# A change to a kernel

A Trainium2 kernel in raw Bass. Each change is traced through the code before it is run; then its result is given, and at the end why.

## The inputs

From the reference program:

~~~python
D_MODEL = 1024
BATCH = 1
SEQ = 1024
DEPTH = 1
DEC_BATCH = 1
DEC_SEQ = 32
PAST_LEN = 1024
CHUNK = 64
N_META = 16
HEAD_DIM = 64
FOX_HEADS = 8
SB_HEADS = 8
FOX_WIDTH = FOX_HEADS * HEAD_DIM
SB_WIDTH = SB_HEADS * HEAD_DIM
Q_BLOCK = 128
NORM_EPS = 1e-6
MASK_VALUE = -1e30
PEER_HEADS = 8
PEER_N_KEYS = 128
PEER_N_EXPERTS = PEER_N_KEYS * PEER_N_KEYS
PEER_DK = 256
PEER_HALF = PEER_DK // 2
PEER_TOPK = 16
PEER_BLOCK = 256
IN_SIZES = (FOX_WIDTH, FOX_WIDTH, FOX_WIDTH, FOX_HEADS, SB_WIDTH, SB_WIDTH, SB_WIDTH, D_MODEL, D_MODEL)
IN_WIDTH = sum(IN_SIZES)
SPLIT_POINTS = tuple(int(s) for s in np.cumsum(IN_SIZES)[:-1])
kernel_name = "gated_fox_stickbreak_peer_stream_step"
_drawn_inputs = setup_inputs
def setup_inputs(seed: int = 0) -> dict:
    key = jax.random.key(seed)
    ks = jax.random.split(key, 24)
    nrm = lambda k, shape, s=1.0: jax.random.normal(k, shape, jnp.float32) * s
    cache_len = N_META + PAST_LEN
    return {
        "x_prompt": nrm(ks[0], (BATCH, SEQ, D_MODEL)),
        "x_sample": nrm(ks[1], (DEC_BATCH, DEC_SEQ, D_MODEL)),
        "cache_fox_k": nrm(ks[2], (DEPTH, DEC_BATCH, cache_len, FOX_HEADS, HEAD_DIM)),
        "cache_fox_v": nrm(ks[3], (DEPTH, DEC_BATCH, cache_len, FOX_HEADS, HEAD_DIM)),
        "cache_fox_logf": jax.nn.log_sigmoid(2.0 + nrm(ks[4], (DEPTH, DEC_BATCH, cache_len, FOX_HEADS), 0.5)),
        "cache_sb_k": nrm(ks[5], (DEPTH, DEC_BATCH, cache_len, SB_HEADS, HEAD_DIM)),
        "cache_sb_v": nrm(ks[6], (DEPTH, DEC_BATCH, cache_len, SB_HEADS, HEAD_DIM)),
        "meta_tokens": nrm(ks[7], (N_META, D_MODEL)),
        "norm_mix": 1.0 + nrm(ks[8], (DEPTH, D_MODEL), 0.02),
        "w_in": nrm(ks[9], (DEPTH, D_MODEL, IN_WIDTH), D_MODEL ** -0.5),
        "b_forget": 2.0 + nrm(ks[10], (DEPTH, FOX_HEADS), 0.1),
        "fox_q_norm": 1.0 + nrm(ks[11], (DEPTH, HEAD_DIM), 0.02),
        "fox_k_norm": 1.0 + nrm(ks[12], (DEPTH, HEAD_DIM), 0.02),
        "w_o_fox": nrm(ks[13], (DEPTH, FOX_WIDTH, D_MODEL), FOX_WIDTH ** -0.5),
        "w_o_sb": nrm(ks[14], (DEPTH, SB_WIDTH, D_MODEL), SB_WIDTH ** -0.5),
        "w_out": nrm(ks[15], (DEPTH, D_MODEL, D_MODEL), D_MODEL ** -0.5),
        "norm_ffn": 1.0 + nrm(ks[16], (DEPTH, D_MODEL), 0.02),
        "w_peer_q": nrm(ks[17], (DEPTH, D_MODEL, PEER_HEADS * PEER_DK), D_MODEL ** -0.5),
        "peer_sub_keys_1": nrm(ks[18], (DEPTH, PEER_N_KEYS, PEER_HALF), PEER_HALF ** -0.5),
        "peer_sub_keys_2": nrm(ks[19], (DEPTH, PEER_N_KEYS, PEER_HALF), PEER_HALF ** -0.5),
        "expert_u": nrm(ks[20], (DEPTH, PEER_N_EXPERTS, D_MODEL), D_MODEL ** -0.5),
        "expert_v": nrm(ks[21], (DEPTH, PEER_N_EXPERTS, D_MODEL), PEER_HEADS ** -0.5),
    }
def setup_inputs(seed=0):
    import zlib
    import numpy as np
    out = dict(_drawn_inputs(seed))
    spreads = {}
    factors = {'cache_fox_logf': 74.27,
     'norm_mix': 2.693,
     'fox_q_norm': 5.33,
     'fox_k_norm': 3.129,
     'norm_ffn': 4.852}
    for name, (base, spread) in spreads.items():
        noise = np.random.default_rng([zlib.crc32(name.encode()), seed]).standard_normal(out[name].shape)
        drawn = base * np.exp(spread * noise) if base else spread * noise
        out[name] = __import__('jax').numpy.asarray(drawn.astype(out[name].dtype))
    for name, factor in factors.items():
        out[name] = (out[name] * factor).astype(out[name].dtype)
    return out
~~~

## The kernel

This version passes the check below. Parts that the changes do not touch are left out, as marked.

~~~python
from contextlib import ExitStack
import concourse.bass as bass
from concourse import mybir
F32 = mybir.dt.float32
F32R = mybir.dt.float32r
BF16 = mybir.dt.bfloat16
U32 = mybir.dt.uint32
ALU = mybir.AluOpType
ACT = mybir.ActivationFunctionType
AX = mybir.AxisListType
P = 128
D = 1024
KD = D // P
HEADS = 8
DH = 64
# ... lines 16 to 18 left out
NS = 32
# ... lines 20 to 24 left out
SAMPLES = TILES - 1
EPS = 1e-6
MASK = -1e30
KINDS = 2
BANK = 512
# ... lines 30 to 32 left out
PAIRS = HEADS // 2
PW = 2 * DH
LOT = 4
NU = 10
ND = 4
# ... lines 38 to 45 left out
def first_row(t):
    return t * P
def query_rows(t):
    return P if t != SAMPLES else NS
# ... lines 50 to 80 left out
class Projections:
    def __init__(self):
# ... lines 83 to 87 left out
        for g, tiles in enumerate(NEW):
            for c in range(COLS):
                for ti, t in enumerate(tiles):
                    staged += 1
                    self.staged[g, c, ti] = staged
                    slot = self.slot(g, c, ti)
# ... lines 94 to 111 left out
    def slot(self, g, c, ti):
# ... lines 113 to 124 left out
def turn_groups(t):
    blocks = key_blocks(t)
    return [blocks[i:i + 4] for i in range(0, len(blocks), 4)]
class Plan:
    def __init__(self):
        self.units, self.pairs, self.cks = [], [], []
        self.first, self.end, self.first_pair = [], [], []
        for g, subs in enumerate(WAVES):
            self.first_pair.append(len(self.pairs))
            self.first.append(len(self.units))
            for sub in subs:
                for hp in range(PAIRS):
                    for hh in range(2):
                        for t in sub:
                            ti = sum(subs, ()).index(t)
                            for k in range(KINDS):
                                self.units.append((g, len(self.pairs), len(self.cks), hp, hh, t, ti, t - sub[0], k))
                        self.cks.append((g, sub, hp * 2 + hh))
                    self.pairs.append((g, sub, hp))
# ... lines 144 to 166 left out
        for i, (g, sub, hp) in enumerate(self.pairs):
            total[i % 2] += 16 * (12 if sub[0] == SAMPLES else 8)
            self.pair_loaded.append(total[i % 2])
        self.tiles = [sum(subs, ()) for subs in WAVES]
# ... lines 171 to 191 left out
def merge_steps(tiles):
    steps = [("outputs",), ("y", 0), ("y", 1), ("merged",), ("h", 0), ("h", 1), ("norm",), ("turned",)]
    picks = [(hp, ti) for hp in range(PAIRS) for ti in range(len(tiles))]
# ... lines 195 to 206 left out
def stream(nc, io, dram, keep, consts):
# ... lines 208 to 210 left out
    ident, ident_b, masks, iota16 = consts["ident"], consts["ident_b"], consts["masks"], consts["iota16"]
# ... lines 212 to 214 left out
    with ExitStack() as ctx:
        sb = lambda n, s, d=F32: ctx.enter_context(nc.sbuf_tensor(n, s, d))
        sem = lambda n: ctx.enter_context(nc.semaphore(n))
        uv = [sb(f"uv{i}", [P, 2, D]) for i in range(NU)]
        nr = [sb(f"nr{i}", [P, D]) for i in range(3)]
        held = [sb(f"held{i}", [P, D]) for i in range(2)]
        diag = [sb(f"diag{i}", [P, P]) for i in range(ND)]
        rows_u = sb("rows_u", [P, 4, NK], U32)
        gw = sb("gw", [P, 4, NK])
        dots = [sb(f"dots{i}", [P, LOT]) for i in range(2)]
        gel = [sb(f"gel{i}", [P, LOT]) for i in range(2)]
# ... lines 226 to 232 stand in the diff
        sel = sb("sel", [P, NS])
        stat = sb("stat", [P, 2, 4])
        st = sb("st", [P, 4])
        ones = sb("ones", [P, 1])
        g_mix = sb("g_mix", [P, KD])
        gam = sb("gam", [P, 2, DH])
# ... lines 239 to 254 left out
        at[0] = ARENA - KINDS * (KS + 10 * PW + 2 * P)
        kt0 = [carve(KS) for _ in range(KINDS)]
        vt0 = [carve(10, PW) for _ in range(KINDS)]
        qt0 = [carve(2 * P) for _ in range(KINDS)]
        at[0] = 0
        kt = [[kt0[k], carve(KS)] for k in range(KINDS)]
        vt = [[vt0[k], carve(10, PW)] for k in range(KINDS)]
        qt = [[qt0[k], carve(2 * P)] for k in range(KINDS)]
        ck = [carve(KS) for _ in range(3)]
        prob = [[carve(KS) for _ in range(2)] for _ in range(KINDS)]
        low = [carve(KS) for _ in range(2)]
        probt = [carve(10, P) for _ in range(2)]
# ... lines 267 to 269 left out
        gate = [carve(KINDS, D) for _ in range(2)]
        ot = carve(KD, 2 * P)
# ... lines 272 to 279 left out
        n2t = ot
# ... lines 281 to 283 left out
        at[0] = gates_at + KINDS * D
# ... lines 285 to 288 left out
        xt = ot
# ... lines 290 to 296 left out
        assert at[0] <= gates_at + 2 * KINDS * D
        at[0] = gates_at + 2 * KINDS * D + KD * 2 * P
        lt = carve(1 + 3 * P)[0:HEADS]
        tst += [carve(BANK)]
        xt_third = carve(KD, P)
        stage += [carve(BANK) for _ in range(2)]
        assert at[0] <= ARENA - KINDS * (KS + 10 * PW + 2 * P)
        tst += [xh[0][:, 0:BANK]]
        ct = xh[1][0:HEADS, 0:1 + 3 * P]
        xr = xh + [arena[:, ARENA - D:ARENA]]
        ls, cs = carve(KS)[0:HEADS], carve(KS)[0:HEADS]
# ... lines 308 to 314 stand in the diff
        xt_in, xg_ready = sem("xt_in"), sem("xg_ready")
        xr_in = [sem(f"xr_in{i}") for i in range(ABREAST)]
        rows_sq, ms_ready, rt_ready, rstd_ready = sem("rows_sq"), sem("ms_ready"), sem("rt_ready"), sem("rstd_ready")
        proj_ready, staged = sem("proj_ready"), sem("staged")
        hms, hrt, normed = sem("hms"), sem("hrt"), sem("normed")
        col_turned, col_turned_out = sem("col_turned"), sem("col_turned_out")
        s_stored = [sem(f"s_stored{i}") for i in range(2 * ABREAST)]
# ... lines 322 to 330 left out
        piece_taken = [sem(f"piece_taken{k}") for k in range(KINDS)]
        minimum, magnitude, exponent = sem("minimum"), sem("magnitude"), sem("exponent")
        probs, inverted = sem("probs"), sem("inverted")
        turned, turned_out = sem("turned_b"), sem("turned_b_out")
        summed_up, o_out = sem("summed_up"), sem("o_out")
        gates_in = [sem(f"gates_in{i}") for i in range(2)]
        x_in = [sem(f"x_in_m{i}") for i in range(2)]
# ... lines 338 to 340 left out
        o_turned, ot_out = sem("o_turned"), sem("ot_out")
        y_ready, merged = sem("y_ready"), sem("merged")
# ... lines 343 to 372 left out
        def banks_before(g):
            return PAIRS * plan.tiles[g][0]
# ... lines 375 to 382 left out
        def wait_chunk_used(eng, n):
# ... lines 384 to 398 left out
            elif c < 4:
                eng.wait_ge(y_ready, 2 * first + (c // 2 + 1) * nt)
            else:
                eng.wait_ge(h_ready, 2 * first + (c // 2 - 1) * nt)
        with nc.Block() as block:
            @block.sync
            def _(sp):
                def load_pair(i):
                    g, sub, hp = plan.pairs[i]
                    if i >= 2:
                        sp.wait_ge(summed_up, plan.pair_last[i - 2] + 1)
                    rows = slice(hp * PW, (hp + 1) * PW)
                    t0, n = sub[0], len(sub)
                    for k, (q, key, v_p, v_s, key_past, v_past) in enumerate((
                            (dram["q_fox"], dram["k_fox"], io["fv_p"], io["fv_s"], io["cache_fox_k_t"], io["cache_fox_v"]),
# ... lines 414 to 436 left out
                def load_chunk(g, c):
                    n = chunk_no(g, 2 * COLS + c)
                    wait_chunk_used(sp, n - NW)
                    sp.dma_start(wring[n % NW], io["w_stream"][c]).then_inc(chunk_in[n % NW], 16)
                def load_half(g, c):
# ... lines 442 to 444 left out
                    src = io["w_main"][c % 2 * 4 * P:(c % 2 + 1) * 4 * P, c // 2 * BANK:(c // 2 + 1) * BANK]
                    sp.dma_start(wring[n % NW].rearrange("p (k n) -> p k n", k=4),
                                 src.rearrange("(k p) n -> p k n", p=P)).then_inc(chunk_in[n % NW], 16)
                def pack_samples():
# ... lines 449 to 451 left out
                    for i in range(4):
                        part, cols = slice(i * NS, (i + 1) * NS), slice(i * NS, (i + 1) * NS)
# ... lines 454 to 457 left out
                def load_rows(g):
                    if g:
                        sp.wait_ge(q_ready, wave_heads(g))
                    for ti, t in enumerate(NEW[g][:2]):
                        r = rows_of(t)
                        sp.dma_start(xt[:, :, ti * P:ti * P + r],
                                     io["x_t"][:, first_row(t):first_row(t) + r].rearrange("(k p) n -> p k n", p=P)).then_inc(xt_in, 16)
                    if g:
                        sp.wait_ge(h_stored, 16 * plan.tiles[g][0])
                    for ti, t in enumerate(NEW[g]):
                        r = rows_of(t)
                        sp.dma_start(xr[ti][0:r], io["x"][first_row(t):first_row(t) + r, :]).then_inc(xr_in[ti], 16)
                def store_forget(g):
                    sp.wait_ge(logf_ready, g + 1)
                    for ti, t in enumerate(NEW[g]):
                        store_rows(sp, (io["logf_p"], io["logf_s"]), logf[:, ti, :], t, v_stored)
# ... lines 474 to 480 left out
                def project(g):
                    if not g:
                        sp.dma_start(g_mix[:], io["norm_mix"]).then_inc(small_in, 16)
                        sp.dma_start(gam[:, 0, :], io["fox_q_norm"].partition_broadcast(P)).then_inc(small_in, 16)
                        sp.dma_start(gam[:, 1, :], io["fox_k_norm"].partition_broadcast(P)).then_inc(small_in, 16)
                        sp.dma_start(bf[:], io["b_forget"].partition_broadcast(P)).then_inc(small_in, 16)
                        sp.dma_start(wff[:], io["w_ff"].rearrange("(k p) n -> p k n", p=P)).then_inc(small_in, 16)
                        sp.dma_start(ls[:, 0:PAST], io["cache_logf_t"]).then_inc(small_in, 16)
# ... lines 489 to 494 left out
                    sp.dma_start(xt_third[:, :, 0:rows_of(t)],
                                 io["x_t"][:, first_row(t):first_row(t) + rows_of(t)].rearrange("(k p) n -> p k n", p=P)).then_inc(xt_in, 16)
                    if not g:
                        for i, name in enumerate(("sub_keys_1_t", "sub_keys_2_t")):
                            sp.dma_start(skt[:, i, :], io[name]).then_inc(sk_in, 16)
                    for c in range(COLS):
# ... lines 501 to 505 left out
                        if c == 7 and g:
                            for i in range(NT):
                                sp.wait_ge(t_stored[i], proj.all_t[g][i])
                            for ti in range(len(NEW[g])):
                                sp.wait_ge(s_stored[proj.slot(g, 4, ti)], proj.s_stored[g, 4, ti])
                                sp.wait_ge(s_stored[proj.slot(g, 5, ti)], proj.s_stored[g, 5, ti])
# ... lines 512 to 519 left out
                for g, tiles in enumerate(plan.tiles):
# ... lines 521 to 525 left out
                    for i, pair in enumerate(plan.pairs):
                        if pair[0] == g:
                            if g == 0 or not NEW[g] or i != plan.first_pair[g]:
                                load_pair(i)
                            load_ck(2 * i)
                            load_ck(2 * i + 1)
                    sp.wait_ge(o_out, plan.end[g])
                    for c in range(NW):
                        load_chunk(g, c)
# ... lines 535 to 546 stand in the diff
                    for ti, t in enumerate(tiles):
                        r = query_rows(t)
                        sp.wait_ge(h_added, 2 * tiles[0] + len(tiles) + ti + 1)
                        sp.dma_start(dram["h"][first_row(t):first_row(t) + r, :], xh[ti][0:r]).then_inc(h_stored, 16)
                    for c in range(8 + NW, CHUNKS):
                        load_chunk(g, c)
                    sp.wait_ge(h_stored, 16 * (tiles[-1] + 1))
                pack_samples()
            @block.gpsimd
            def _(pool):
                def gather(k):
# ... lines 558 to 562 left out
                    pool.indirect_dma_start(out=uv[k % NU][:].rearrange("p a n -> p (a n)"), out_offset=None,
                                            in_=io["expert_uv"][:, :],
                                            in_offset=bass.IndirectOffsetOnAxis(ap=slot_index(k), axis=0)
                                            ).then_inc(uv_in[k % NU], 16)
                def store_tile(t):
                    r = query_rows(t)
                    pool.wait_ge(ended, t + 1)
                    at = t * P
                    dst = io["y_p"][at:at + P, :] if t != SAMPLES else io["y_s"]
                    pool.dma_start(dst, held[t % 2][0:r]).then_inc(y_stored, 16)
                def load_tile(t):
                    r = query_rows(t)
# ... lines 575 to 580 left out
                    pool.dma_start(held[t % 2][0:r], dram["h"][first_row(t):first_row(t) + r, :]).then_inc(h_in, 16)
# ... lines 582 to 595 left out
            def _(pe):
                def scores(n):
                    g, pair, cki, hp, hh, t, ti, tj, k = plan.units[n]
                    r, w = query_rows(t), keys_of(t)
                    diag_at = w - r
                    half = slice(hh * DH, (hh + 1) * DH)
                    pe.wait_ge(pair_in[pair % 2], plan.pair_loaded[pair])
                    for m, c0, c1 in plan.pieces[n]:
# ... lines 604 to 607 left out
                        mm = nc.tensor.matmul(pb[0:r, m % 3, 0:c1 - c0], qt[k][pair % 2][half, tj * P:tj * P + r],
                                              kt[k][pair % 2][half, c0:c1], start=True, stop=not masked)
                        if masked:
                            m0 = max(diag_at, c0)
                            mm = nc.tensor.matmul(pb[0:r, m % 3, m0 - c0:c1 - c0], ident_b[:, 0:r],
                                                  masks[:, k, m0 - diag_at:c1 - diag_at], start=False, stop=True)
                        mm.then_inc(scored, 1)
                def turn(n, group):
                    g, pair, cki, hp, hh, t, ti, tj, k = plan.units[n]
                    r = query_rows(t)
                    i, blocks = plan.turns[n][group]
# ... lines 619 to 621 left out
                        pe.wait_ge(turned_out, i - 1)
                    for j, (slot, c0, w) in enumerate(blocks):
                        mm = nc.tensor.transpose(pb[0:w, 3 + i % 2, j * P:j * P + r], prob[k][plan.kind_no[n] % 2][0:r, c0:c0 + w],
                                                 ident[0:r, 0:r])
                    mm.then_inc(turned, 1)
                def values(n):
# ... lines 628 to 640 stand in the diff
                    for k in range(b * LOT, (b + 1) * LOT):
                        if plan.on_dve(k):
                            continue
                        n = pe_slots[k]
                        first, last = pe_slots[t * NK], pe_slots[slots_to(t)] - 1
                        if n == first and t:
# ... lines 647 to 649 left out
                        for c in range(2):
                            mm = nc.tensor.matmul(pv[:, c * BANK:(c + 1) * BANK], diag[n % ND][:],
                                                  uv[k % NU][:, 1, c * BANK:(c + 1) * BANK], start=n == first, stop=n == last)
                        mm.then_inc(valued, 1)
                def fold():
                    pe.wait_ge(sel_made, 1)
                    pe.wait_ge(closed, 1)
                    for c in range(2):
                        mm = nc.tensor.matmul(pv[0:NS, c * BANK:(c + 1) * BANK], sel[:], held[SAMPLES % 2][:, c * BANK:(c + 1) * BANK],
                                              start=True, stop=True)
                    mm.then_inc(folded, 1)
# ... lines 661 to 676 left out
                def merge(g):
                    tiles = plan.tiles[g]
                    nt = len(tiles)
                    width = sum(query_rows(t) for t in tiles)
                    chunk = lambda c: chunk_no(g, 2 * COLS + c)
                    def turn_outputs():
# ... lines 683 to 693 stand in the diff
                        for k in range(KINDS):
                            n = chunk(c * 2 + k)
                            pe.wait_ge(chunk_in[n % NW], 16 * (n // NW + 1))
                            for ti, t in enumerate(tiles):
                                r = query_rows(t)
# ... lines 699 to 705 stand in the diff
                            if k == 0:
                                mm.then_inc(chunk_used, 1)
                    def turn_merged():
                        for ti, t in enumerate(tiles):
                            r = query_rows(t)
                            pe.wait_ge(merged, 2 * tiles[0] + nt + ti + 1)
                            if ti:
                                pe.wait_ge(mt_out, t)
                            for f in range(KD):
                                mm = nc.tensor.transpose(pturn[:, f, 0:r], gate[ti][0:r, 0, f * P:(f + 1) * P], ident[0:r, 0:r])
                            mm.then_inc(m_turned, 1)
                    def project_merged(c):
                        pe.wait_ge(mt_out, tiles[-1] + 1)
                        for half in range(2):
                            n = chunk(4 + c * 2 + half)
                            pe.wait_ge(chunk_in[n % NW], 16 * (n // NW + 1))
                            for ti, t in enumerate(tiles):
                                r = query_rows(t)
                                for f in range(4):
                                    mm = nc.tensor.matmul(pb[0:r, ti * 2 + c, :], mt[:, half * 4 + f, ti * P:ti * P + r],
                                                          wring[n % NW][:, f * BANK:(f + 1) * BANK],
                                                          start=half == 0 and f == 0, stop=half == 1 and f == 3)
                                if half:
                                    mm.then_inc(h_ready, 1)
                            if half == 0:
                                mm.then_inc(chunk_used, 1)
                    def turn_normed():
                        for ti, t in enumerate(tiles):
                            r = query_rows(t)
# ... lines 735 to 737 left out
                            for f in range(KD):
                                mm = nc.tensor.transpose(pturn[:, f, 0:r], nr[t % 3][0:r, f * P:(f + 1) * P], ident[0:r, 0:r])
                            mm.then_inc(n_turned, 1)
                    def queries(h):
# ... lines 742 to 747 left out
                        for half in range(2):
                            for f in range(KD):
                                mm = nc.tensor.matmul(pb[:, 4 + h % 2, half * 2 * P:half * 2 * P + width],
                                                      wring[n % NW][:, (f * 2 + half) * P:(f * 2 + half + 1) * P], n2t[:, f, 0:width],
                                                      start=f == 0, stop=f == KD - 1)
                        mm.then_inc(q_ready, 1)
                    def scores_of(h):
                        pe.wait_ge(q_out, wave_heads(g) + h + 1)
                        for ti, t in enumerate(tiles):
                            r = query_rows(t)
# ... lines 758 to 760 left out
                            for half in range(2):
                                mm = nc.tensor.matmul(pb[0:r, i % 4, (h % 2 * 2 + half) * P:(h % 2 * 2 + half + 1) * P],
                                                      qh[h % 2][:, half, ti * P:ti * P + r], skt[:, half, :], start=True, stop=True)
                            if h % 2:
                                mm.then_inc(s_ready, 1)
                        if h % 2 == 0:
                            mm.then_inc(s_made, 1)
# ... lines 768 to 786 left out
                def project(g):
                    tiles = NEW[g]
                    def forget():
                        for ti, t in enumerate(tiles):
                            for k in range(KD):
                                mm = nc.tensor.matmul(pf[0:rows_of(t), ti * HEADS:(ti + 1) * HEADS], x_turned(ti, k, rows_of(t)),
                                                      wff[:, k, :], start=k == 0, stop=k == KD - 1)
                        mm.then_inc(ff_ready, 1)
                    def column_half(c, half):
                        n = chunk_no(g, 2 * c + half)
                        pe.wait_ge(chunk_in[n % NW], 16 * (n // NW + 1))
                        w = wring[n % NW].rearrange("p (k n) -> p k n", k=4)
                        for ti, t in enumerate(tiles):
                            r = rows_of(t)
                            if half == 0 and proj.behind(g, c, ti):
                                pe.wait_ge(staged, proj.behind(g, c, ti))
                            for f in range(4):
                                mm = nc.tensor.matmul(pb[0:r, proj.bank(g, c, ti), :], x_turned(ti, half * 4 + f, r), w[:, f, :],
                                                      start=half == 0 and f == 0, stop=half == 1 and f == 3)
                            if half:
                                mm.then_inc(proj_ready, 1)
                        if half == 0:
                            mm.then_inc(chunk_used, 1)
                    def turn_column(c, ti):
# ... lines 811 to 817 left out
                        for f in range(4):
                            mm = nc.tensor.transpose(pt[:, f * P:f * P + r], stage[proj.slot(g, c, ti)][0:r, f * P:(f + 1) * P], ident[0:r, 0:r])
                        mm.then_inc(col_turned, 1)
                    def turn_logs():
                        pe.wait_ge(logf_ready, g + 1)
                        for ti, t in enumerate(tiles):
                            r = rows_of(t)
                            mm = nc.tensor.transpose(pf[0:HEADS, ti * P:ti * P + r], logf[0:r, ti, :], ident[0:r, 0:r])
                        mm.then_inc(lt_ready, 1)
                    def turn_sums():
                        pe.wait_ge(c_ready, g + 2)
                        at = 1 if g else 1 + META
                        for ti, t in enumerate(tiles):
                            src = ct[:, at + ti * P:at + (ti + 1) * P] if t != SAMPLES else cs[:, PAST:KS]
                            mm = nc.tensor.transpose(pf[0:query_rows(t), ti * HEADS:(ti + 1) * HEADS], src, ident[0:HEADS, 0:HEADS])
                        mm.then_inc(cq_ready, 1)
# ... lines 834 to 840 left out
                    for c in range(COLS):
                        for half in range(2):
                            column_half(c, half)
                            if c - 1 in QK:
                                turn_column(c - 1, half)
# ... lines 846 to 869 left out
            def _(act):
                step = Chain(act, act_step)
                def magnitudes(n):
                    g, pair, cki, hp, hh, t, ti, tj, k = plan.units[n]
                    r, w, i = query_rows(t), keys_of(t), plan.kind_no[n]
# ... lines 875 to 881 left out
                    for m, c0, c1 in plan.pieces[n]:
                        act.wait_ge(scored, m + 1)
                        nc.scalar.activation(z[0:r, c0:c1], pb[0:r, m % 3, 0:c1 - c0], ACT.Copy)
                        nc.scalar.activation(mag[0:r, c0:c1], pb[0:r, m % 3, 0:c1 - c0], ACT.Abs).then_inc(piece_taken[1], 1)
                    act.wait_ge(piece_taken[1], plan.taken[plan.pieces[n][-1][0]][1])
                    step(nc.scalar.activation(mag[0:r, 0:w], mag[0:r, 0:w], ACT.Exp, scale=-1.0))
                    nc.scalar.activation(mag[0:r, 0:w], mag[0:r, 0:w], ACT.Ln, bias=1.0).then_inc(magnitude, 1)
                def probabilities(n):
                    g, pair, cki, hp, hh, t, ti, tj, k = plan.units[n]
                    r, w, i = query_rows(t), keys_of(t), plan.kind_no[n]
                    p = prob[k][i % 2][0:r, 0:w]
                    if k == 0:
                        act.wait_ge(minimum, i + 1)
                        nc.scalar.activation(p, p, ACT.Exp, scale=-1.0, bias=stat[0:r, i % 2, 0:1],
                                             accum_out=stat[0:r, i % 2, 1:2]).then_inc(probs, 1)
# ... lines 897 to 899 left out
                def turn_out(n):
                    r = query_rows(plan.units[n][5])
                    if n >= 2:
                        act.wait_ge(summed_up, n - 1)
                    for i, blocks in plan.turns[n]:
                        act.wait_ge(turned, i + 1)
                        whole = [slot for slot, c0, w in blocks if w == P]
                        copies = [(j, slot, w) for j, (slot, c0, w) in enumerate(blocks) if w < P]
                        src = pb[:, 3 + i % 2, :].rearrange("p (j q) -> p j q", q=P)
                        if whole:
                            ins = nc.scalar.activation(probt[n % 2][:, whole[0]:whole[-1] + 1, 0:r], src[:, 0:len(whole), 0:r], ACT.Copy)
                        for j, slot, w in copies:
                            ins = nc.scalar.activation(probt[n % 2][0:w, slot, 0:r], src[0:w, j, 0:r], ACT.Copy)
                        ins.then_inc(turned_out, 1)
# ... lines 914 to 924 stand in the diff
                        if plan.on_dve(k):
                            continue
                        n = pe_slots[k]
                        if n >= ND:
                            act.wait_ge(valued, n - ND + 1)
                        nc.scalar.activation(diag[n % ND][:], ident[:], ACT.Copy,
                                             scale=wgt[b % 2][:, k % LOT:k % LOT + 1]).then_inc(diag_made, 1)
# ... lines 932 to 962 left out
                            if plan.lots.get(("attend", g, s), ()):
                                nc.scalar.preload_act_table_set("natural_log_exp_and_others")
                def merge(g):
                    tiles = plan.tiles[g]
                    width = sum(query_rows(t) for t in tiles)
                    def take_outputs():
# ... lines 969 to 975 stand in the diff
                            act.wait_ge(m_turned, t + 1)
                            nc.scalar.activation(mt[:, :, ti * P:ti * P + r], pturn[:, :, 0:r], ACT.Copy).then_inc(mt_out, 1)
                    def norm():
                        for ti, t in enumerate(tiles):
                            r = query_rows(t)
                            act.wait_ge(h_added, 2 * tiles[0] + len(tiles) + ti + 1)
# ... lines 982 to 984 left out
                            nc.scalar.activation(row, xh[ti][0:r], ACT.Square, accum_out=st[0:r, 0:1]).then_inc(h_sq, 1)
# ... lines 986 to 988 left out
                            nc.scalar.activation(row, xh[ti][0:r], ACT.Copy, scale=st[0:r, 3:4]).then_inc(h_normed, 1)
                    def take_normed():
                        for ti, t in enumerate(tiles):
                            r = query_rows(t)
                            act.wait_ge(n_turned, t + 1)
                            nc.scalar.activation(n2t[:, :, ti * P:ti * P + r], pturn[:, :, 0:r], ACT.Copy).then_inc(n2_out, 1)
                    def take_queries(h):
                        act.wait_ge(q_ready, wave_heads(g) + h + 1)
                        if h >= 2 and h % 2 == 0:
                            act.wait_ge(s_made, g * PAIRS + h // 2)
                        if h >= 2 and h % 2:
                            act.wait_ge(s_ready, banks_before(g) + h // 2 * len(tiles))
                        nc.scalar.activation(qh[h % 2][:, :, 0:width], pb[:, 4 + h % 2, :].rearrange("p (a q) -> p a q", a=2)[:, :, 0:width],
                                             ACT.Copy).then_inc(q_out, 1)
                    for s, step in enumerate(merge_steps(tiles)):
# ... lines 1004 to 1014 left out
                        elif step[0] == "experts" and step[2] == EXPERT_PARTS - 2:
                            t = tiles[step[1]]
                            r = query_rows(t)
# ... lines 1018 to 1020 left out
                def project(g):
                    tiles = NEW[g]
                    def turn_out_column(c, ti):
# ... lines 1024 to 1027 left out
                        nc.scalar.activation(tst[n % NT].rearrange("p (g t) -> p g t", g=4)[:, :, 0:r],
                                             pt.rearrange("p (g t) -> p g t", g=4)[:, :, 0:r], ACT.Copy,
                                             scale=DH ** -0.5 if c in (0, 3) else 1.0).then_inc(col_turned_out, 1)
                    def store_column(c):
                        for ti, t in enumerate(tiles):
                            r, sem = rows_of(t), s_stored[proj.slot(g, c, ti)]
                            row = stage[proj.slot(g, c, ti)]
                            if c == 1:
                                act.wait_ge(normed, proj.normed[g, c, ti])
                                store_rows(act, (io["fk_p"], io["fk_s"]), row, t, sem)
                            elif c in (2, 4, 5):
                                act.wait_ge(staged, proj.staged[g, c, ti])
                                store_rows(act, {2: (io["fv_p"], io["fv_s"]), 4: (io["sk_p"], io["sk_s"]), 5: (io["sv_p"], io["sv_s"])}[c],
                                           row, t, sem)
                            elif c >= 6:
                                act.wait_ge(staged, proj.staged[g, c, ti])
                                act.dma_start(dram["gates"][first_row(t):first_row(t) + r, (c - 6) * BANK:(c - 5) * BANK], row[0:r]).then_inc(sem, 16)
# ... lines 1045 to 1051 left out
                    def take_column(c, ti):
                        r, slot = rows_of(tiles[ti]), proj.slot(g, c, ti)
                        act.wait_ge(proj_ready, proj.staged[g, c, ti])
                        if c >= 2:
                            if c - 2 in QK:
                                act.wait_ge(col_turned, proj.turned[g, c - 2, ti] + 1)
                            if proj.s_stored[g, c - 2, ti]:
                                act.wait_ge(s_stored[slot], proj.s_stored[g, c - 2, ti])
                        nc.scalar.activation(stage[slot][0:r], pb[0:r, proj.bank(g, c, ti), :], ACT.Sigmoid if c >= 6 else ACT.Copy,
                                             scale=rstd[0:r, ti:ti + 1]).then_inc(staged, 1)
# ... lines 1062 to 1066 left out
                    def logs():
                        act.wait_ge(ff_mag, tiles_to(g + 1))
                        for ti, t in enumerate(tiles):
                            r = rows_of(t)
                            step(nc.scalar.activation(ffa[0:r, ti], ffa[0:r, ti], ACT.Exp, scale=-1.0))
                            nc.scalar.activation(ffa[0:r, ti], ffa[0:r, ti], ACT.Ln, bias=1.0).then_inc(ff_log, 1)
                    def take_logs():
                        act.wait_ge(lt_ready, g + 1)
                        if g:
                            n = len(tiles) * P
                            nc.scalar.activation(lt[:, 1:1 + n], pf[0:HEADS, 0:n], ACT.Copy).then_inc(lt_out, 1)
                        else:
                            nc.scalar.activation(lt[:, 1 + META:1 + META + 2 * P], pf[0:HEADS, 0:2 * P], ACT.Copy).then_inc(lt_out, 1)
                            nc.scalar.activation(ls[:, PAST:KS], pf[0:HEADS, 2 * P:2 * P + NS], ACT.Copy).then_inc(lt_out, 1)
                            nc.scalar.activation(lt[:, 1:1 + META], pf[0:HEADS, 2 * P + NS:2 * P + LAST], ACT.Copy).then_inc(lt_out, 1)
# ... lines 1082 to 1124 left out
            def _(dve):
# ... lines 1126 to 1131 left out
                def invert(n):
                    g, pair, cki, hp, hh, t, ti, tj, k = plan.units[n]
# ... lines 1134 to 1137 left out
                    nc.vector.reciprocal(stat[0:r, i % 2, 2:3], stat[0:r, i % 2, 1:2]).then_inc(inverted, 1)
                def exponents(n):
                    g, pair, cki, hp, hh, t, ti, tj, k = plan.units[n]
                    r, w, i, h = query_rows(t), keys_of(t), plan.kind_no[n], hp * 2 + hh
                    p = prob[k][i % 2]
                    if k == 0:
# ... lines 1144 to 1152 left out
                        nc.vector.tensor_reduce(stat[0:r, i % 2, 0:1], p[0:r, 0:w], AX.X, ALU.min).then_inc(minimum, 1)
# ... lines 1154 to 1286 left out
                def merge(g):
                    tiles = plan.tiles[g]
                    def merge_rows(c):
                        cols = slice(c * BANK, (c + 1) * BANK)
                        for ti, t in enumerate(tiles):
                            r = query_rows(t)
                            dve.wait_ge(gates_in[ti], 16 * (g + 1))
                            dve.wait_ge(y_ready, 2 * tiles[0] + c * len(tiles) + ti + 1)
# ... lines 1295 to 1302 left out
                    def add_rows(c):
                        cols = slice(c * BANK, (c + 1) * BANK)
                        for ti, t in enumerate(tiles):
                            r = query_rows(t)
                            dve.wait_ge(x_in[ti], 16 * (g + 1))
                            dve.wait_ge(h_ready, 2 * tiles[0] + c * len(tiles) + ti + 1)
                            nc.vector.tensor_tensor(xh[ti][0:r, cols], xh[ti][0:r, cols], pb[0:r, ti * 2 + c, :], ALU.add).then_inc(h_added, 1)
# ... lines 1310 to 1334 left out
                nc.vector.tensor_reduce(sel[:], ident[:].rearrange("p (s t) -> p t s", s=4), AX.X, ALU.add).then_inc(sel_made, 1)
                def project(g):
                    tiles = NEW[g]
                    def head_norms(c):
                        for ti, t in enumerate(tiles):
# ... lines 1340 to 1344 left out
                            nc.vector.tensor_scalar(hs[0:r, ti, 0, :], hs[0:r, ti, 0, :], 1.0 / DH, EPS, ALU.mult, ALU.add).then_inc(hms, 1)
# ... lines 1346 to 1426 left out
def constants(nc, consts):
    with ExitStack() as ctx:
        made = ctx.enter_context(nc.semaphore("made"))
        with nc.Block() as block:
            @block.gpsimd
            def _(pool):
                step = Chain(pool, made)
                ident, ident_b, masks = consts["ident"], consts["ident_b"], consts["masks"]
# ... lines 1435 to 1444 left out
def build(nc, io):
# ... lines 1446 to 1451 left out
    with ExitStack() as ctx:
        def sb(group, n, s, d=F32):
            group[n] = ctx.enter_context(nc.sbuf_tensor(n, s, d))
        sb(consts, "ident", [P, P])
# ... lines 1456 to 1470 left out
def kernel(**inputs):
# ... lines 1472 to 1479 left out
    blocks = lambda m, w: m.reshape(m.shape[0] // P, P, m.shape[1] // w, w)
# ... lines 1481 to 1497 left out
    io = {n: nc.dram_tensor(n, list(v.shape), mybir.dt.from_np(v.dtype), kind="ExternalInput").ap() for n, v in arrays.items()}
    for n, shape, _ in OUTPUTS:
        io[n] = nc.dram_tensor(f"out_{n}", list(shape), F32, kind="ExternalOutput").ap()
# ... lines 1501 to 1503 left out
~~~

## The check

Each version is built for the chip and then run in the instruction-level simulator with its race detector on. The run must end, and the outputs must be finite and agree with the reference within bounds. A version can fail by a data race, a semaphore race, a deadlock, NaN or inf, wrong values, a read of memory that it has not written, or a refusal by the build. The simulator fills memory that was never written with NaN and refuses most reads of bytes that still belong to an earlier tile.

## Change 1, to the kernel above

~~~diff
--- before.py
+++ after.py
@@ -226,7 +226,8 @@
         wgt = [sb(f"wgt{i}", [P, LOT]) for i in range(2)]
         skt = sb("skt", [P, 2, NK])
         o_rows = [sb(f"o{i}", [P, KINDS, WID]) for i in range(2)]
-        o = [[o_rows[i][:, k, :] for i in range(2)] for k in range(KINDS)]
+        o = [o_rows[i][:, 0, :] for i in range(2)]
+        o_t = [[o_rows[i][:, k, :].rearrange("p (f q) -> p f q", f=PAIRS) for i in range(2)] for k in range(KINDS)]
         xh = [o_rows[i][:].rearrange("p k n -> p (k n)") for i in range(2)]
         rows_pk = sb("rows_pk", [P, NK // 4], U32)
         gw_pk = sb("gw_pk", [P, NK // 4])
@@ -308,7 +309,7 @@
         assert at[0] <= ARENA - D
         pv = ctx.enter_context(nc.psum_tensor("pv", [P, D], F32))
         pb = ctx.enter_context(nc.psum_tensor("pb", [P, 6, BANK], F32))
-        po = pb[:, 5, 0:DH]
+        po = pb[:, 5, 0:2 * P].rearrange("p (i q) -> p i q", i=2)
         pt, pf = pb[:, 4, :], pb[:, 5, :]
         pturn = pb[:, 4:6, :].rearrange("p a (b n) -> p (a b) n", n=P)
         small_in = sem("small_in")
@@ -535,12 +536,12 @@
                     for ti, t in enumerate(tiles):
                         r = query_rows(t)
                         sp.dma_start(gate[ti][0:r], dram["gates"][first_row(t):first_row(t) + r, :].rearrange("p (k n) -> p k n", k=KINDS)).then_inc(gates_in[ti], 16)
-                    sp.wait_ge(o_turned, tiles[-1] + 1)
-                    for ti, t in enumerate(tiles):
-                        r = query_rows(t)
-                        sp.dma_start(xh[ti][0:r], io["x"][first_row(t):first_row(t) + r, :]).then_inc(x_in[ti], 16)
                     for c in range(NW, 8 + NW):
                         if c == NW + 4:
+                            for ti, t in enumerate(tiles):
+                                r = query_rows(t)
+                                sp.wait_ge(y_ready, 2 * tiles[0] + len(tiles) + ti + 1)
+                                sp.dma_start(xh[ti][0:r], io["x"][first_row(t):first_row(t) + r, :]).then_inc(x_in[ti], 16)
                             sp.wait_ge(merged, 2 * (tiles[-1] + 1))
                             sp.dma_start(g_row, io["norm_ffn"].partition_broadcast(P)).then_inc(g_in, 16)
                         load_chunk(g, c)
@@ -628,13 +629,15 @@
                     g, pair, cki, hp, hh, t, ti, tj, k = plan.units[n]
                     r = query_rows(t)
                     pe.wait_ge(turned_out, plan.turns[n][-1][0] + 1)
-                    if n:
-                        pe.wait_ge(o_out, n)
+                    if n >= 2:
+                        pe.wait_ge(o_out, n - 1)
                     blocks = key_blocks(t)
                     for j, (slot, c0, w) in enumerate(blocks):
-                        mm = nc.tensor.matmul(po[0:r], probt[n % 2][0:w, slot, 0:r],
-                                              vt[k][pair % 2][0:w, slot, hh * DH:(hh + 1) * DH],
-                                              start=j == 0, stop=j == len(blocks) - 1)
+                        p, v = probt[n % 2][0:w, slot, 0:r], vt[k][pair % 2][0:w, slot, hh * DH:(hh + 1) * DH]
+                        if k:
+                            mm = nc.tensor.matmul(po[hh * DH:(hh + 1) * DH, n % 2, 0:r], v, p, start=j == 0, stop=j == len(blocks) - 1)
+                        else:
+                            mm = nc.tensor.matmul(po[0:r, n % 2, 0:DH], p, v, start=j == 0, stop=j == len(blocks) - 1)
                     mm.then_inc(summed_up, 1)
                 def background(b):
                     t = tile_of(b * LOT)
@@ -683,11 +686,8 @@
                         pe.wait_ge(o_out, plan.end[g])
                         for ti, t in enumerate(tiles):
                             r = query_rows(t)
-                            if ti:
-                                pe.wait_ge(ot_out, t)
-                            for k in range(KINDS):
-                                for f in range(4):
-                                    mm = nc.tensor.transpose(pturn[:, k * 4 + f, 0:r], o[k][ti][0:r, f * P:(f + 1) * P], ident[0:r, 0:r])
+                            for f in range(PAIRS):
+                                mm = nc.tensor.transpose(pturn[:, ti * 4 + f, 0:r], o[ti][0:r, f * P:(f + 1) * P], ident[0:r, 0:r])
                             mm.then_inc(o_turned, 1)
                     def project_outputs(c):
                         pe.wait_ge(ot_out, tiles[-1] + 1)
@@ -699,7 +699,8 @@
                                 if c and k == 0:
                                     pe.wait_ge(merged, 2 * tiles[0] + ti + 1)
                                 for f in range(4):
-                                    mm = nc.tensor.matmul(pb[0:r, ti * 2 + k, :], ot[:, k * 4 + f, ti * P:ti * P + r],
+                                    out_t = o_t[1][ti][:, f, 0:r] if k else ot[:, f, ti * P:ti * P + r]
+                                    mm = nc.tensor.matmul(pb[0:r, ti * 2 + k, :], out_t,
                                                           wring[n % NW][:, f * BANK:(f + 1) * BANK], start=f == 0, stop=f == 3)
                                 if k:
                                     mm.then_inc(y_ready, 1)
@@ -914,11 +915,14 @@
                 def take_output(n):
                     g, pair, cki, hp, hh, t, ti, tj, k = plan.units[n]
                     r, i, h = query_rows(t), plan.kind_no[n], hp * 2 + hh
+                    act.wait_ge(summed_up, n + 1)
                     if k == 0:
                         act.wait_ge(inverted, i + 1)
-                    act.wait_ge(summed_up, n + 1)
-                    nc.scalar.activation(o[k][ti][0:r, h * DH:(h + 1) * DH], po[0:r], ACT.Copy,
-                                         scale=1.0 if k else stat[0:r, i % 2, 2:3]).then_inc(o_out, 1)
+                        nc.scalar.activation(o[ti][0:r, h * DH:(h + 1) * DH], po[0:r, n % 2, 0:DH], ACT.Copy,
+                                             scale=stat[0:r, i % 2, 2:3]).then_inc(o_out, 1)
+                    else:
+                        half = slice(hh * DH, (hh + 1) * DH)
+                        nc.scalar.activation(o_t[1][ti][half, hp, 0:r], po[half, n % 2, 0:r], ACT.Copy).then_inc(o_out, 1)
                 def diagonals(b):
                     act.wait_ge(weighted, b + 1)
                     for k in range(b * LOT, (b + 1) * LOT):
@@ -969,7 +973,7 @@
                         for ti, t in enumerate(tiles):
                             r = query_rows(t)
                             act.wait_ge(o_turned, t + 1)
-                            nc.scalar.activation(ot[:, :, ti * P:ti * P + r], pturn[:, :, 0:r], ACT.Copy).then_inc(ot_out, 1)
+                            nc.scalar.activation(ot[:, 0:PAIRS, ti * P:ti * P + r], pturn[:, ti * 4:ti * 4 + 4, 0:r], ACT.Copy).then_inc(ot_out, 1)
                     def take_merged():
                         for ti, t in enumerate(tiles):
                             r = query_rows(t)
~~~

### Trace

1. The diff, hunk by hunk.
 - `o` becomes kind 0 only, `o_rows[i][:, 0, :]`. The new `o_t[k][i]` is a `[P, 4, 128]` view of row k of the same buffer.
 - `po` goes from `pb[:, 5, 0:DH]` to two 128-column halves of `pb[:, 5, 0:256]`, all in bank 5.
 - In SP, the wait on `o_turned` goes. The x loads into `xh` move to c == NW + 4, behind `y_ready`.
 - `values` waits `o_out` at n - 1 instead of n. Kind 1 now multiplies with v stationary and writes partitions `hh*DH` onward.
 - `turn_outputs` turns kind 0 only, into `pturn[:, ti*4+f]`, without the `ot_out` wait.
 - `project_outputs` reads `o_t[1]` for k = 1.
 - `take_output` splits by kind, and its two waits swap.
 - `take_outputs` copies four blocks.

2. Layout of kind 1. Does the direct transposed result equal the old transposed one? The old block f of `ot` held features f*128 to f*128+127 on partitions, where feature = h*64 + d and h = hp*2 + hh. The new write is `o_t[1][ti][half, hp, 0:r]`, with partition hh*64 + d and block hp. Feature hp*128 + hh*64 + d is the same. For hp = 0, hh = 1 it is partitions 64:128, block 0; for hp = 3, hh = 1, features 448 to 511. All four blocks and both halves are written before `o_out` reaches `plan.end[g]`, and `turn_outputs` waits for that. No unwritten bytes reach the k = 1 matmul, samples (r = 32) included, because it reads only `0:r`.

3. Operands. `matmul(po[hh*DH:(hh+1)*DH, n%2, 0:r], v, p)`: v is `[w, 64]`, p is `[w, r]`, and the result is `[64, r]`. The start partition is 0 or 64, and 128 columns fit one bank. `po` slot 1 covers bytes 512 to 1023 of bank 5. The ScalarE read and write sit on the same partitions (`half`), in fp32. The shapes are legal.

4. `xh` against `o_t`. `xh[ti]` is all of `o_rows[ti]`, so may the x load overwrite `o_t[1]` too early? The last reader is `project_outputs(1)`, k = 1. `y_ready` rises once per (c, ti), so its value for c = 1 is 2*tiles[0] + nt + ti + 1, exactly the SP wait. With tiles (0, 1) that is 3 for ti = 0 and 4 for ti = 1. Kind 0's bytes were read by `turn_outputs`, earlier on the same in-order TensorE. The overwrite is ordered.

5. Does the new SP wait lock? Before c == NW + 4, SP has issued stream chunks 0 to NW + 3, which contain the four output chunks. `project_outputs(1)` also needs `merged` for c = 0, which needs the gates, loaded just before this loop. None of these need x. `add_rows` alone needs x, and it comes later. No cycle appears in the printed lines.

6. `turn_outputs` without the `ot_out` wait. `pturn` covers banks 4 and 5. ti = 0 writes blocks 0 to 3, bank 4; ti = 1 writes blocks 4 to 7, bank 5. `take_outputs` reads `ti*4:ti*4+4`, the same bank as its own tile, after `o_turned` t + 1. While ScalarE reads bank 4, TensorE writes bank 5. The pair is apart in banks, and `project_outputs` waits for `ot_out` at tiles[-1] + 1 before anything further. This closes.

7. The data in `po` under the relaxed wait. Units alternate k = 0, 1, so even n uses slot 0 and odd n slot 1. values(0) and values(1) wait for no `o_out`. values(2) waits for `o_out` 1, which is take_output(0), the previous reader of slot 0. values(3) waits for 2, take_output(1). The last unit N - 1 waits for N - 2, the reader of its own slot. Bytes are therefore protected. `start=True` in the other slot clears written-bits over the whole bank in the written quadrants, but unit n - 1's sum was complete before values(n) on the TensorE queue, and only bits are cleared, so the values stand.

8. The bank under the relaxed wait. Can values(n) write while take_output(n - 1) reads? take_output(1) waits `summed_up` 2 and reads `po[0:64, 1, 0:r]` in bank 5. values(2) waits `o_out` 1 and its own `turned_out`, then writes `po[0:128, 0, 0:64]`, also bank 5, quadrants 0 to 3. `o_out` 1 says nothing of take_output(1). The old wait `o_out` 2 was the explicit edge. In a middle trip, values(17), kind 1, writes quadrants 0 and 1 or 2 and 3, while take_output(16) may read `po[0:128, 0, 0:64]`: again the same bank and shared quadrants. The Trainium skill's PSUM page says that TensorE writing and ScalarE reading one bank × quadrant collide even at disjoint columns.

9. Is there another edge? values(n) waits for `turned_out` of unit n's last group, raised by `turn_out(n)` on ScalarE. ScalarE is strict FIFO, so the edge exists only if take_output(n - 1) is issued before the last copy of turn_out(n). That calling order is in the left-out lines. The printed `turn_out` waits `summed_up` at n - 1, meaning values(n - 2) finished. Both the old wait and its relaxation have effect only when take_output(n - 1) follows turn_out(n). `scored` and `pair_in` add no such edge. No printed line restores the order.

10. `take_output`'s swapped waits. Both semaphores only grow and both are met before the read, so the swap is neutral. The kind-1 branch dropped scale 1.0, which changes nothing.

11. Weighing. Layout, operands, `xh` reuse, SP progress and the split of `pturn` all hold. The riskiest access is the TensorE write of one `po` half beside the ScalarE read of the other in bank 5. Only an unseen issue order could close it, and the purpose of the relaxed wait points against that order. The forecast is a PSUM bank conflict in the first units of attention, with moderate confidence.

Verdict before the run: it fails with a data race (chance of passing: 36 in 100).

### Result

The version failed with a data race.

~~~text
PsumBankConflict: PSUM bank conflict (core 0): PE WRITE(pb) and the earlier Activation READ(pb) both use PSUM bank 7, partitions 0-31, and nothing orders them: the earlier instruction is Activation instruction #123 and engine PE is only synchronized with Activation instructions through #121.
Prior Instruction I-13684 : ACT Activation wait:S[inverted]>=1 out=[dt.float32@o0_set:[[1024, 128], [1, 64]]] in=[dt.float32@pb_set+2560:[[3072, 128], [1, 64]], 0, dt.float32@stat_set+2:[[8, 128], [1, 1]], 0] func=ActivationFunctionType.Copy  update:S[o_out]++1
Current Instruction I-5514 :  PE Matmult wait:S[turned_b_out]>=2 out=[dt.float32@pb_set+2688:[[3072, 64], [1, 128]]] in=[dt.float32@arena_set+16144:[[22640, 128], [1, 128]], dt.float32@arena_set+20848:[[22640, 128], [1, 64]]] start_tensor_calc=True stop_tensor_calc=False tile_size=(128, 64) tile_position=(0, 0) 
~~~

## Trying a fix

Step 8 found it: the message's pair is `values(1)` writing `pb_set+2688` beside `take_output(0)` reading `pb_set+2560`, both in bank 7, which is `pb[:, 5]`. `values(1)` has no `o_out` wait; restoring count n supplies it. Both `po` slots share that bank.

~~~diff
--- before.py
+++ after.py
@@ -630,6 +630,6 @@
                     r = query_rows(t)
                     pe.wait_ge(turned_out, plan.turns[n][-1][0] + 1)
-                    if n >= 2:
-                        pe.wait_ge(o_out, n - 1)
+                    if n:
+                        pe.wait_ge(o_out, n)
                     blocks = key_blocks(t)
                     for j, (slot, c0, w) in enumerate(blocks):
~~~

With `o_out` at n, `take_output(n - 1)` has finished before `values(n)` writes bank 5, whichever slot either uses. The kernel before the change ran with this same count, so a new deadlock is unlikely. The transposed kind-1 output and the later x loads stay. What remains is that the first fault stopped the run before the 64-partition sums, the read of `o_t` and the new `y_ready` wait were fully exercised. They hold when recounted. Chance of passing: 86 in 100.

The patched version passed the check.

The pass bears out that `o_out` at n closes the reported pair and that no further fault shows in the simulator; the patched version was not run on a chip. The patch cures the race. It gives up the overlap of `values(n)` with `take_output(n - 1)`, so the two slots of `po` no longer buy anything. The transposed kind 1, the moved x loads and the `pturn` split stay, none of them tested alone.

## Why change 1 failed

The rule is exclusive use of a PSUM bank × quadrant by one engine at a time; it comes from the Trainium skill's PSUM page. Before the change, `pe.wait_ge(o_out, n)` kept TensorE out of the bank until ScalarE had read the previous unit.

A chip can be harmed too: that page measured TensorE writes against ScalarE reads in one bank × quadrant, disjoint columns included, as `PSUM_COLLISION`, mostly with wrong data read. This kernel's timing on a chip is not run.

The trace in hindsight. The forecast was right. Step 8 decided it: same bank, shared quadrants, and the dropped explicit edge. It took values(2) against take_output(1) and values(17) against take_output(16); the reported pair is one unit earlier, by the same mechanism, and step 7 had noted that values(1) waits for no `o_out`.

Steps 9 and 11 leaned on the left-out order of the ScalarE calls. The message settles that doubt for the first pair: PE was synchronized with Activation only to a point before the read. The patched version keeps the layout, `xh` and `pturn` changes of steps 2 to 6, which its pass supports in the simulator only.

To carry over. When a PSUM buffer is split into two slots and the wait on its reader is relaxed by one, check that the slots lie in different banks or quadrants, since disjoint columns of one bank × quadrant still collide when TensorE writes while ScalarE reads. Where they share a bank × quadrant, look for a remaining wait that covers the previous slot's read, on that read or on a later compute instruction of the reader's queue, not just on an earlier one.
